# A change to a kernel

A Trainium2 kernel in Tile. Each change is traced through the code before it is run; then its result is given, and at the end why.

## The inputs

From the reference program:

~~~python
D_MODEL = 1024
BATCH = 1
SEQ = 1024
DEPTH = 1
PLE_DIM = 256
D_FF = 2816
CONV_CH = 512
CONV_K = 3
SSM_WIDTH = 512
SSM_GROUP = 16
SSM_GROUPS = SSM_WIDTH // SSM_GROUP
SSM_STATE = 64
ALPHA = (2.0 * DEPTH) ** 0.25
BETA = (8.0 * DEPTH) ** -0.25
LN_EPS = 1e-5
IN_COLS = 3 * CONV_CH + SSM_WIDTH + 2 * D_MODEL
kernel_name = "hybrid_conv_s5_macaron_deepnorm_block"
_first_inputs = setup_inputs
_narrow_inputs = setup_inputs
~~~

The reference program's inputs, by name, type and shape:

~~~text
x: float32 [1, 1024, 1024]
p: float32 [1, 1, 1024, 256]
ffn1_w_in: float32 [1, 1024, 5632]
ffn1_w_out: float32 [1, 2816, 1024]
ln1_g: float32 [1, 1024]
ln1_b: float32 [1, 1024]
mix_w_in: float32 [1, 1024, 4096]
conv_w: float32 [1, 3, 512]
conv_b: float32 [1, 512]
conv_w_out: float32 [1, 512, 1024]
ssm_lam_re: float32 [1, 32, 64]
ssm_lam_im: float32 [1, 32, 64]
ssm_log_step: float32 [1, 32]
ssm_b_re: float32 [1, 32, 64, 16]
ssm_b_im: float32 [1, 32, 64, 16]
ssm_c_re: float32 [1, 32, 16, 64]
ssm_c_im: float32 [1, 32, 16, 64]
ssm_d: float32 [1, 32, 16]
ssm_w_glu: float32 [1, 512, 2048]
mix_w_out: float32 [1, 1024, 1024]
ln2_g: float32 [1, 1024]
ln2_b: float32 [1, 1024]
ffn2_w_in: float32 [1, 1024, 5632]
ffn2_w_out: float32 [1, 2816, 1024]
ln3_g: float32 [1, 1024]
ln3_b: float32 [1, 1024]
ple_w_in: float32 [1, 256, 1024]
ple_w_gate: float32 [1, 1024, 1024]
ln4_g: float32 [1, 1024]
ln4_b: float32 [1, 1024]
~~~

## The kernel

This version passes the check below. Parts that the changes do not touch are left out, as marked.

~~~python
import math
from contextlib import ExitStack
import concourse.bass as bass
import concourse.tile as tile
from concourse import mybir
from concourse.masks import make_identity
F32 = mybir.dt.float32
F32R = mybir.dt.float32r
I32 = mybir.dt.int32
AF = mybir.ActivationFunctionType
ALU = mybir.AluOpType
P = 128
ALPHA = 2.0 ** 0.25
EPS = 1e-5
D = 1024
NT = 8
NK = 8
NFF = 22
MAGIC = 12582912.0
class Block:
    def __init__(self, ctx, tc):
        self.tc, self.nc = tc, tc.nc
        nc = self.nc
        self.bufs = dict(A8=14, Ws=7, Wh=3, Wl=3, H=4, O=4, T=6, E=3, pm=6, pt=2)
        self.sb = ctx.enter_context(tc.tile_pool(name="sb", bufs=1))
        self.ps = ctx.enter_context(tc.tile_pool(name="ps", bufs=1, space=bass.MemoryType.PSUM))
        self.dram = ctx.enter_context(tc.tile_pool(name="dram", bufs=1, space=bass.MemoryType.DRAM))
        self.region = None
        self.ident = self.c("ident", [P, P])
        make_identity(nc, self.ident)
    def open_region(self, name):
        self.close_region()
        self.region = ExitStack()
        self.rp = self.region.enter_context(self.tc.tile_pool(name=name, bufs=1))
    def close_region(self):
        if self.region is not None:
            self.region.close()
        self.region = None
    def r(self, tag, shape, bufs, dt=F32):
        return self.rp.tile(shape, dt, tag=tag, name=tag, bufs=bufs)
    def t(self, tag, shape, dt=F32, name=None):
        return self.sb.tile(shape, dt, tag=tag, name=name or tag, bufs=self.bufs[tag])
    def c(self, name, shape, dt=F32):
        return self.sb.tile(shape, dt, tag=name, name=name, bufs=1)
    def carve(self, tile_):
        used = [0]
        def take(shape, dt=F32):
            n = math.prod(shape[1:])
            v = tile_[0:shape[0], used[0]:used[0] + n]
            used[0] += n
            if dt != F32:
                v = v.bitcast(dt)
            if len(shape) == 3:
                v = v.rearrange("p (a b) -> p a b", b=shape[2])
            elif len(shape) == 4:
                v = v.rearrange("p (a b c) -> p a b c", b=shape[2], c=shape[3])
            return v
        return take
    def pm(self, shape=(P, 512)):
        return self.ps.tile(list(shape), F32, tag="pm", name="pm", bufs=self.bufs["pm"])
    def pt(self, shape=(P, 512)):
        return self.ps.tile(list(shape), F32, tag="pt", name="pt", bufs=self.bufs["pt"])
    def split(self, src, hi, lo, lo_eng=None):
        self.nc.scalar.copy(hi, src)
        (lo_eng or self.nc.vector).tensor_tensor(lo, src, hi.bitcast(F32), ALU.subtract)
    def stage(self, src, after=None):
        st = self.t("Ws", [P, 512])
        if after is not None:
            self.nc.gpsimd.tensor_copy(st[:, 0:1], after)
        self.nc.sync.dma_start(st, src)
        return st
    def split_w(self, st):
        wh, wl = self.t("Wh", [P, 512], F32R), self.t("Wl", [P, 512], F32R)
        self.split(st, wh, wl)
        return wh, wl
    def passes(self, ps, w, x, start):
        for k in range(4):
            sl = slice(k * P, (k + 1) * P)
            for i, (a, b) in enumerate(((0, 0), (0, 1), (1, 0))):
                self.nc.tensor.matmul(ps, w[a][:, sl], x[b](k), start=(start and k == 0 and i == 0),
                                      stop=(k == 3 and i == 2), skip_group_check=not start)
    def project(self, blocks, x, n_b):
        ps = [self.pm(), self.pm()]
        for kb in range(n_b):
            w = self.split_w(self.stage(blocks[kb]))
            for k in range(4):
                sl = slice(k * P, (k + 1) * P)
                for i, (a, b) in enumerate(((0, 0), (0, 1), (1, 0))):
                    for h in range(2):
                        self.nc.tensor.matmul(ps[h], w[a][:, sl], x(kb, h)[b](k),
                                              start=(kb == 0 and k == 0 and i == 0),
                                              stop=(kb == n_b - 1 and k == 3 and i == 2))
        return ps
    def load_row(self, src, hi, lo, after=None):
        for h in range(2):
            sl = slice(h * 512, (h + 1) * 512)
            self.split(self.stage(src[:, sl], after), hi[:, sl], lo[:, sl])
    def out_phase(self, hs, ws, acc, scale, bank, after=None):
        nc = self.nc
        n = len(hs)
        for s in range(NT):
            for dh in range(2):
                ps = bank()
                cols = slice(dh * 512, (dh + 1) * 512)
                for j in range(n):
                    (hh, hl), (wh, wl) = hs[j], ws[j]
                    for i, (a, b) in enumerate(((hh, wh), (hh, wl), (hl, wh))):
                        nc.tensor.matmul(ps, a[:, s * P:(s + 1) * P], b[:, cols],
                                         start=(j == 0 and i == 0), stop=(j == n - 1 and i == 2))
                nc.vector.scalar_tensor_tensor(acc[s][:, cols], ps, scale, acc[s][:, cols],
                                               ALU.mult, ALU.add)
            if after is not None:
                after(s)
    def normalize(self, acc):
        v = self.nc.vector
        def small(name, n, dt=F32):
            return self.sb.tile([P, n], dt, tag=name, name=name, bufs=2)
        st, mv = small("ln_st", 12), small("ln_mv", 2)
        for h in range(2):
            v.bn_stats(st[:, 6 * h:6 * h + 6], acc[:, h * 512:(h + 1) * 512])
        v.bn_aggr(mv, st.rearrange("p (a b) -> p a b", b=6))
        var, hv, y, t = (small(f"ln_{i}", 1) for i in "vhyt")
        v.tensor_scalar(var, mv[:, 1:2], EPS / ALPHA ** 2, None, ALU.add)
        v.tensor_scalar(hv, var, -0.5, None, ALU.mult)
        v.tensor_scalar(t.bitcast(I32), var.bitcast(I32), 1, None, ALU.logical_shift_right)
        v.tensor_scalar(y.bitcast(I32), t.bitcast(I32), -1, 0x5F3759DF, ALU.mult, ALU.add)
        for _ in range(4):
            v.scalar_tensor_tensor(t, y, hv, y, ALU.mult, ALU.mult)
            v.scalar_tensor_tensor(y, t, 1.5, y, ALU.add, ALU.mult)
        v.tensor_scalar(acc, acc, mv[:, 0:1], y, ALU.subtract, ALU.mult)
    def load_gb(self, g, b, name):
        gb = self.c(name, [P, 2, NK])
        self.nc.sync.dma_start(gb[:, 0, :], g)
        self.nc.sync.dma_start(gb[:, 1, :], b)
        return gb
    def features(self, t, gb, half, y):
        nc = self.nc
        ps = self.pt([P, 4, P])
        for k4 in range(4):
            k = half * 4 + k4
            nc.tensor.transpose(ps[:, k4, :], t[:, k * P:(k + 1) * P], self.ident)
        for k4 in range(4):
            k = half * 4 + k4
            nc.scalar.activation(y[:, k4, :], ps[:, k4, :], AF.Identity,
                                 bias=gb[:, 1, k:k + 1], scale=gb[:, 0, k:k + 1])
    def affine(self, acc, g, b):
        gps = self.nc.gpsimd
        for h in range(2):
            sl = slice(h * 512, (h + 1) * 512)
            gb = []
            for v in (g, b):
                tl = self.t("T", [P, 512], name="gb")
                gps.tensor_copy(tl[:, 0:1], acc[0][:, 0:1])
                self.nc.sync.dma_start(tl, v[sl].partition_broadcast(P))
                gb.append(tl)
            for s in range(NT):
                gps.tensor_tensor(acc[s][:, sl], acc[s][:, sl], gb[0], ALU.mult)
                gps.tensor_tensor(acc[s][:, sl], acc[s][:, sl], gb[1], ALU.add)
    def new_op(self, name):
        return self.t("A8", [P, 4, 512], F32R, name=name + "h"), self.t("A8", [P, 4, 512], F32R, name=name + "l")
    @staticmethod
    def op(pair):
        return (lambda k: pair[0][:, k, :]), (lambda k: pair[1][:, k, :])
    def plain_sink(self, blocks, gb):
        def sink(s, t):
            cols = slice((s % 4) * P, (s % 4 + 1) * P)
            for half in range(2):
                y = self.t("T", [P, 4, P])
                self.features(t, gb, half, y)
                hi, lo = blocks[half][s // 4]
                self.split(y, hi[:, :, cols], lo[:, :, cols])
        return sink
    def winograd_sink(self, xs, gb):
        kept = {}
        gps = self.nc.gpsimd
        def put(name, y, s):
            cols = slice((s % 4) * P, (s % 4 + 1) * P)
            hi, lo = xs[name]
            self.split(y, hi[:, :, cols], lo[:, :, cols])
        def sink(s, t):
            if s < 4:
                y = self.t("H", [P, 8, P], name="y")
                kept[s] = y
                for half in range(2):
                    self.features(t, gb, half, y[:, 4 * half:4 * half + 4])
                    put(("11", "21")[half], y[:, 4 * half:4 * half + 4], s)
                return
            b11, b21 = kept[s - 4][:, 0:4], kept[s - 4][:, 4:8]
            b12, b22 = self.t("T", [P, 4, P], name="b12"), self.t("T", [P, 4, P], name="b22")
            t1 = self.t("T", [P, 4, P], name="t1")
            self.features(t, gb, 0, b12)
            gps.tensor_tensor(t1, b12, b11, ALU.subtract)
            put("t1", t1, s)
            self.features(t, gb, 1, b22)
            put("22", b22, s)
            gps.tensor_tensor(b12, b22, b12, ALU.subtract)
            put("t3", b12, s)
            gps.tensor_tensor(t1, b22, t1, ALU.subtract)
            put("t2", t1, s)
            gps.tensor_tensor(t1, b21, t1, ALU.subtract)
            put("t4", t1, s)
        return sink
    def new_xs(self):
        return {n: self.new_op("x" + n) for n in ("11", "21", "t1", "t2", "t3", "22", "t4")}
    def first_operands(self, xT):
        nc = self.nc
        xs = self.new_xs()
        self.open_region("init")
        p = {}
        for n, kh, th in (("11", 0, 0), ("12", 0, 1), ("22", 1, 1), ("21", 1, 0)):
            for j in range(2):
                p[n, j] = self.r("xp", [P, 2, 512], 8)
                nc.sync.dma_start(p[n, j], xT[:, kh, th, 2 * j:2 * j + 2, :])
        def put(n, j, y):
            hi, lo = xs[n]
            self.split(y, hi[:, 2 * j:2 * j + 2], lo[:, 2 * j:2 * j + 2])
        tt = [self.t("H", [P, 2, 512], name="t1") for _ in range(2)]
        for j in range(2):
            put("11", j, p["11", j])
        for j in range(2):
            nc.gpsimd.tensor_tensor(tt[j], p["12", j], p["11", j], ALU.subtract)
            put("t1", j, tt[j])
        for j in range(2):
            nc.vector.tensor_tensor(tt[j], p["22", j], tt[j], ALU.subtract)
            put("t2", j, tt[j])
        for j in range(2):
            nc.gpsimd.tensor_tensor(p["12", j], p["22", j], p["12", j], ALU.subtract)
            put("t3", j, p["12", j])
        for j in range(2):
            put("21", j, p["21", j])
        for j in range(2):
            put("22", j, p["22", j])
        for j in range(2):
            nc.gpsimd.tensor_tensor(tt[j], p["21", j], tt[j], ALU.subtract)
            put("t4", j, tt[j])
        return xs
    def ffn(self, xs, w_in, w_out, acc, after):
        nc = self.nc
        gps, vec = nc.gpsimd, nc.vector
        def products(f):
            a11, a21, a22, a12 = (self.stage(w_in[i][kb]) for i, kb in
                                  ((f, 0), (NFF + f, 0), (NFF + f, 1), (f, 1)))
            b1, b3, b2, b4 = self.pm(), self.pm(), self.pm(), self.pm()
            def prod(ps, a, x, start=True):
                self.passes(ps, self.split_w(a), self.op(xs[x]), start)
            prod(b1, a11, "11")
            u2 = self.t("E", [P, 512], name="u2")
            nc.scalar.copy(u2, b1)
            s = self.t("Ws", [P, 512], name="s")
            gps.tensor_tensor(s, a21, a22, ALU.add)
            prod(b3, s, "t1")
            p5 = self.t("T", [P, 512], name="p5")
            nc.scalar.copy(p5, b3)
            gps.tensor_tensor(s, s, a11, ALU.subtract)
            prod(b2, s, "t2")
            vec.tensor_tensor(u2, b2, u2, ALU.add)
            gps.tensor_tensor(a21, a11, a21, ALU.subtract)
            prod(b4, a21, "t3")
            u3 = self.t("T", [P, 512], name="u3")
            vec.tensor_tensor(u3, b4, u2, ALU.add)
            gps.tensor_tensor(s, a12, s, ALU.subtract)
            prod(b1, a12, "21", start=False)
            g1 = self.t("E", [P, 512], name="g1")
            nc.scalar.activation(g1, b1, AF.Silu)
            prod(b3, s, "22", start=False)
            g2 = self.t("T", [P, 512], name="g2")
            vec.tensor_tensor(g2, b3, u2, ALU.add)
            nc.scalar.activation(g2, g2, AF.Silu)
            prod(b4, a22, "t4", start=False)
            vec.tensor_tensor(u2, b4, u2, ALU.add)
            gps.tensor_tensor(u3, u3, p5, ALU.add)
            vec.tensor_tensor(g1, g1, u2, ALU.mult)
            vec.tensor_tensor(g2, g2, u3, ALU.mult)
            return g1, g2
        def finish(gs):
            hh, hl = self.t("H", [P, D], F32R, name="hh"), self.t("H", [P, D], F32R, name="hl")
            for h in range(2):
                sl = slice(h * 512, (h + 1) * 512)
                self.split(gs[h], hh[:, sl], hl[:, sl])
            return hh, hl
        def load_out(f):
            wh, wl = self.t("O", [P, D], F32R, name="woh"), self.t("O", [P, D], F32R, name="wol")
            self.load_row(w_out[f * P:(f + 1) * P, :], wh, wl)
            return wh, wl
        prev = None
        for c in range(NFF // 2):
            hs, ws = [], []
            for j in range(2):
                f = 2 * c + j
                g = products(f)
                if j == 0 and prev is not None:
                    self.out_phase(*prev, acc, 0.5 / ALPHA, self.pt)
                hs.append(finish(g))
                ws.append(load_out(f))
            prev = (hs, ws)
        self.out_phase(*prev, acc, 0.5 / ALPHA, self.pm, after=after)
    def exp_small(self, out, x, n, tmp):
        nc = self.nc
        v = nc.vector
        xc, k, r, p, ki = (self.r1(f"{tmp}_{i}", [P, n], I32 if i == "ki" else F32)
                           for i in ("xc", "k", "r", "p", "ki"))
        v.tensor_scalar(xc, x, -88.0, 89.0, ALU.max, ALU.min)
        v.tensor_scalar(k, xc, 1.4426950408889634, MAGIC, ALU.mult, ALU.add)
        v.tensor_scalar(k, k, -MAGIC, None, ALU.add)
        v.scalar_tensor_tensor(r, k, -0.693359375, xc, ALU.mult, ALU.add)
        v.scalar_tensor_tensor(r, k, 2.12194440e-4, r, ALU.mult, ALU.add)
        v.tensor_scalar(p, r, 1.0 / 5040, None, ALU.mult)
        for c in (1.0 / 720, 1.0 / 120, 1.0 / 24, 1.0 / 6, 0.5, 1.0):
            v.scalar_tensor_tensor(p, p, c, r, ALU.add, ALU.mult)
        v.tensor_scalar(p, p, 1.0, None, ALU.add)
        v.tensor_scalar(k, k, 127.0, None, ALU.add)
        v.tensor_copy(ki, k)
        v.tensor_scalar(ki, ki, 23, None, ALU.logical_shift_left)
        v.tensor_tensor(out, p, ki.bitcast(F32), ALU.mult)
# ... lines 315 to 352 left out
    def r1(self, name, shape, dt=F32):
        return self.scratch(shape, dt)
    def cmul(self, v, outr, outi, ar, ai, br, bi, t0, t1):
        v.tensor_tensor(outr, ar, br, ALU.mult)
        v.tensor_tensor(t0, ai, bi, ALU.mult)
        v.tensor_tensor(outi, ar, bi, ALU.mult)
        v.tensor_tensor(t1, ai, br, ALU.mult)
        v.tensor_tensor(outr, outr, t0, ALU.subtract)
        v.tensor_tensor(outi, outi, t1, ALU.add)
    def ssm_params(self, prm, dsk):
        nc = self.nc
        v = nc.vector
        G = 16
# ... lines 366 to 413 left out
        v.tensor_tensor(u0, nr, lim, ALU.mult)
        v.tensor_tensor(qi, qi, u0, ALU.subtract)
        v.tensor_tensor(qi, qi, den, ALU.mult)
        self.s_q = (qr, qi)
    def ssm_quarter(self, q, uk, sT, prm):
        nc = self.nc
        gps, vec = nc.gpsimd, nc.vector
        g0 = 4 * q
        gs = slice(g0, g0 + 4)
        pw = [x[:, gs, :] for x in self.s_pw]
        B4 = [P, 4, 8, 16]
        take = self.carve(self.t("E", [P, 512], name="bc"))
        bc = take([P, 4, 64]).rearrange("p a (b c) -> p a b c", c=16)
        nc.sync.dma_start(bc, prm[:, q])
        cc = [bc[:, 2], bc[:, 3]]
        bbt = take([P, 2, 4, 16])
        t0, t1 = self.t("T", [P, 4, 16]), self.t("T", [P, 4, 16])
        self.cmul(gps, bbt[:, 0], bbt[:, 1], bc[:, 0], bc[:, 1],
                  *(x[:, gs].unsqueeze(2).broadcast_to([P, 4, 16]) for x in self.s_q), t0, t1)
        bb = [bbt[:, 0], bbt[:, 1]]
        def outer(dst, x, p0):
            xr, xi = (a.unsqueeze(2).broadcast_to(B4) for a in x)
            pr, pi = (a[:, :, p0:p0 + 8].unsqueeze(3).broadcast_to(B4) for a in pw)
            t0, t1 = self.t("T", B4), self.t("T", B4)
            self.cmul(gps, dst[:, 0], dst[:, 1], pr, pi, xr, xi, t0, t1)
        L = self.r("RR", [P, 2, 4, 8, 16], 3)
        outer(L, bb, 0)
        CP = self.r("RR", [P, 2, 4, 8, 16], 3)
# ... lines 442 to 449 left out
        for ri in range(2):
            gps.memset(bd[ri][0:64, :, 1], 0.0)
            gps.memset(bd[ri][64:128, :, 0], 0.0)
            for h in range(2):
                hp = slice(64 * h, 64 * h + 64)
                nc.scalar.mul(bd[ri][hp, :, h], CP[hp, ri], 1.0 if ri == 0 else -1.0)
        bbd = [self.t("T", [P, 4, 2, 16], name="bbd") for _ in range(2)]
        for ri in range(2):
            gps.memset(bbd[ri], 0.0)
            for h in range(2):
                hp = slice(64 * h, 64 * h + 64)
                nc.scalar.mul(bbd[ri][hp, :, h, :], bb[ri][hp], 1.0 if ri == 0 else -1.0)
                gd = self.dram.tile([8, 16, 240], F32, tag=f"gd{q}", name=f"gd{q}")
        gdv = gd.rearrange("(g h) j r -> (h j) g r", h=2)
        for g2 in range(0, 4, 2):
            gp = self.t("E", [32, 2, 15, 16], name="gp")
            gps.memset(gp[:, :, 0:7, :], 0.0)
            for g in (g2, g2 + 1):
                ps = self.pt([P, 512])[0:32, 0:128]
                lts = [b[:, g].rearrange("p a b -> p (a b)") for b in bbd]
                for ri in range(2):
# ... lines 471 to 483 left out
        z = [self.sb.tile([P, 2, 4, 1], F32, tag="rz", name="rz", bufs=3)]
# ... lines 485 to 488 left out
        while m < P:
# ... lines 490 to 494 left out
            if m < P:
                zn = self.sb.tile([P, 2, 4, 1], F32, tag="rz", name="rz", bufs=3)
                self.cmul(gps, zn[:, 0], zn[:, 1], zr, zi, zr, zi, t0[:, :, 0:1], t1[:, :, 0:1])
                z.append(zn)
        rho = self.t("T", [P, 4, P], name="rho")
        gps.tensor_copy(rho, self.s_rho[:, gs].unsqueeze(2).broadcast_to([P, 4, P]))
        gps.memset(rho[:, :, 0:1], 0.0)
        ub = self.t("O", [P, 8, P], name="ub")
        for h in range(2):
            ps = self.pt([P, 4, P])
            for g in range(4):
                nc.tensor.transpose(ps[:, g, :], uk[:, 4 * h + g].rearrange("p a b -> p (a b)"), self.ident)
            nc.scalar.copy(ub[:, 4 * h:4 * h + 4, :], ps)
        w = []
        for ri in range(2):
            ps = self.pt([P, 4, P])
            for g in range(4):
                for h in range(2):
                    nc.tensor.matmul(ps[64 * h:64 * h + 64, g, :], Bst[:, ri, g, 64 * h:64 * h + 64],
                                     ub[:, 2 * g + h, :], start=True, stop=True)
            w.append(ps)
        e = self.r("RR", [P, 2, 4, P], 3)
# ... lines 517 to 528 left out
        X = self.r("RR", [P, 2, 4, P], 3)
        gps.memset(X[:, :, :, 0:1], 0.0)
        n = P - 1
        ta, tb = self.t("T", [P, 4, P]), self.t("T", [P, 4, P])
        self.cmul(vec, X[:, 0, :, 1:], X[:, 1, :, 1:], vs[:, 0, :, :n], vs[:, 1, :, :n],
                  c[:, :, :n], s[:, :, :n], ta[:, :, :n], tb[:, :, :n])
        sg = self.t("O", [P, 8, 8, 16], name="sg")
        for b in range(2):
            ps = self.pt([P, 2, 256])
            for j in range(2):
                g = 2 * b + j
                for h in range(2):
                    o = ps[:, j, 128 * h:128 * h + 128]
                    nc.tensor.matmul(o, ub[:, 2 * g + h, :], Tm[:, 2 * g + h, :], start=True, stop=False)
                    for ri in range(2):
                        nc.tensor.matmul(o, X[:, ri, g, :], bd[ri][:, g, h].rearrange("p a b -> p (a b)"),
                                         start=False, stop=(ri == 1))
            for j in range(2):
                nc.scalar.activation(
                    sg[:, :, 4 * b + 2 * j:4 * b + 2 * j + 2, :].rearrange("p s g i -> p g s i"),
                    ps[:, j].rearrange("p (g s i) -> p g s i", g=2, s=8), AF.Gelu_apprx_tanh)
        if q < 2:
            st = self.t("A8", [P, 2, D], F32R, name="sT")
            hi, lo = st[:, 0, :], st[:, 1, :]
        else:
            hi, lo = self.t("H", [P, D], F32R, name="sTh"), self.t("H", [P, D], F32R, name="sTl")
        for h in range(2):
            ps = self.pt([P, 4, P])
            for s4 in range(4):
                nc.tensor.transpose(ps[:, s4, :], sg[:, 4 * h + s4].rearrange("p a b -> p (a b)"), self.ident)
            sl = slice(h * 512, (h + 1) * 512)
            pf = ps.rearrange("p a b -> p (a b)")
            self.split(pf, hi[:, sl], lo[:, sl])
        sT.append((hi, lo))
    def mixer(self, xb, a, spill):
# ... lines 564 to 573 left out
        uk = [self.t("H", [P, 8, 8, 16], name=f"uk{i}") for i in range(4)]
        for s in range(NT):
            ps = self.pm()
            cols = slice((s % 4) * P, (s % 4 + 1) * P)
            for k in range(NK):
                w, xx = self.op(wsu[k // 4]), x(k // 4, s // 4)
                for i, (p, q) in enumerate(((0, 0), (0, 1), (1, 0))):
                    nc.tensor.matmul(ps, xx[p](k % 4)[:, cols], w[q](k % 4),
                                     start=(k == 0 and i == 0), stop=(k == NK - 1 and i == 2))
            for q in range(4):
                nc.scalar.copy(uk[q][:, :, 7 - s, :],
                               ps[:, q * P:(q + 1) * P].rearrange("p (g j) -> p g j", j=16))
        self.ssm_params(a["ssm_prm"], a["ssm_dsk"])
        sT, qT, m1d, gs = [], [], [], []
        def conv_tile(ct):
            cc = self.project(a["w_mix"][4 + ct], x, 2)
            v = self.t("O", [P, NT, P], name="v")
            for h in range(2):
                nc.scalar.copy(v[:, 4 * h:4 * h + 4].rearrange("p a b -> p (a b)"), cc[h])
            ch = self.project(a["w_mix"][8 + ct], x, 2)
            for h in range(2):
                vv = v[:, 4 * h:4 * h + 4].rearrange("p a b -> p (a b)")
                nc.vector.tensor_tensor(vv, ch[h], vv, ALU.mult)
            wrap = self.sb.tile([P, 2, P], F32, tag="wrap", name="wrap", bufs=1)
            nc.vector.memset(wrap[:, :, 0:1], 0.0)
            nc.vector.tensor_copy(wrap[:, :, 1:P], v[:, 6:8, 0:P - 1])
            cb = self.project(a["w_mix"][ct], x, 2)
            qt = self.t("A8", [P, 2, D], F32R, name="qT")
            w = [self.cw[:, ct, i:i + 1] for i in range(4)]
            for h in range(2):
                z = self.t("T", [P, 4, P], name="z")
                nc.scalar.activation(z, v[:, 4 * h:4 * h + 4], AF.Identity, bias=w[3], scale=w[2])
                for lag in (1, 2):
                    tap = w[2 - lag]
                    if h == 0:
                        nc.vector.scalar_tensor_tensor(z[:, 0:lag], wrap[:, 2 - lag:2], tap, z[:, 0:lag],
                                                       ALU.mult, ALU.add)
                        nc.vector.scalar_tensor_tensor(z[:, lag:4], v[:, 0:4 - lag], tap, z[:, lag:4],
                                                       ALU.mult, ALU.add)
                    else:
                        nc.vector.scalar_tensor_tensor(z, v[:, 4 - lag:8 - lag], tap, z, ALU.mult, ALU.add)
                zf = z.rearrange("p a b -> p (a b)")
                nc.vector.tensor_tensor(zf, cb[h], zf, ALU.mult)
                self.split(zf, qt[:, 0, halves[h]], qt[:, 1, halves[h]])
            qT.append((qt[:, 0, :], qt[:, 1, :]))
        for ct in range(4):
            conv_tile(ct)
            self.ssm_quarter(ct, uk[ct], sT, a["ssm_bc"])
        for dt in range(8):
            gc = self.project(a["w_mix"][16 + dt], x, 2)
            yc = self.project(a["w_co"][dt], rows(qT), 1)
            md = self.dram.tile([P, D], F32, tag=f"m1_{dt}", name=f"m1_{dt}")
            for h in range(2):
                g = self.t("T", [P, 512], name="gc")
                nc.scalar.activation(g, gc[h], AF.Sigmoid)
                nc.vector.tensor_tensor(g, yc[h], g, ALU.mult)
                nc.sync.dma_start(md[:, halves[h]], g)
            m1d.append(md)
        self.open_region("res2")
        for dt in range(8):
            ps = self.project(a["w_mix"][24 + dt], x, 2)
            g = self.r("acc", [P, D], NT)
            for h in range(2):
                nc.scalar.activation(g[:, halves[h]], ps[h], AF.Sigmoid)
            gs.append(g)
        merged, wout = [], {}
        def out_row(dt, hi, lo):
            self.load_row(a["mix_w_out"][dt * P:(dt + 1) * P, :], hi, lo, after=gs[7][:, 0:1])
            wout[dt] = (hi, lo)
        for dt in range(8):
            ga = self.project(a["w_glu"][dt], rows(sT), 1)
            gb = self.project(a["w_glu"][8 + dt], rows(sT), 1)
            mt = self.t("A8", [P, 2, D], F32R, name="mt")
            for h in range(2):
                m1 = self.stage(m1d[dt][:, halves[h]])
                sg = self.t("T", [P, 512], name="sg")
                nc.scalar.activation(sg, gb[h], AF.Sigmoid)
                nc.vector.tensor_tensor(sg, ga[h], sg, ALU.mult)
                nc.gpsimd.tensor_tensor(sg, sg, gs[dt][:, halves[h]], ALU.mult)
                nc.gpsimd.tensor_tensor(sg, sg, m1, ALU.add)
                self.split(sg, mt[:, 0, halves[h]], mt[:, 1, halves[h]])
            merged.append((mt[:, 0, :], mt[:, 1, :]))
            if dt < 4:
                wt = self.t("A8", [P, 2, D], F32R, name="wt")
                out_row((7, 0, 1, 2)[dt], wt[:, 0, :], wt[:, 1, :])
        acc = []
        for s in range(NT):
            r = self.r("acc", [P, D], NT)
            nc.gpsimd.tensor_copy(r[:, 0:1], merged[s][0][:, 0:1].bitcast(F32))
            nc.sync.dma_start(r, spill[s])
            acc.append(r)
        for tag, dts in (("H", (3, 4)), ("O", (5, 6))):
            for dt in dts:
                out_row(dt, self.t(tag, [P, D], F32R, name="wt"), self.t(tag, [P, D], F32R, name="wt"))
        for chunk in ((7, 0, 1, 2, 3, 4), (5, 6)):
            args = ([merged[i] for i in chunk], [wout[i] for i in chunk], acc, 1.0 / ALPHA, self.pm)
            if chunk[0] == 7:
                self.out_phase(*args)
        return acc, args
    def run(self, a, out):
        nc = self.nc
        xs = self.first_operands(a["xT"])
        self.eye32 = self.c("eye32", [32, 16])
        nc.vector.tensor_tensor(self.eye32, self.ident[0:32, 0:16], self.ident[0:32, 16:32], ALU.add)
        self.cw = self.c("convw", [P, 4, 4])
        nc.sync.dma_start(self.cw, a["convw"])
        gbT = [self.load_gb(a[f"ln{i}_gT"], a[f"ln{i}_bT"], f"gbT{i}") for i in (1, 2, 3)]
        self.open_region("res")
        acc = []
        for s in range(NT):
            r = self.r("acc", [P, D], NT)
            nc.sync.dma_start(r, a["x_tok"][:, s, :])
            acc.append(r)
        def then(acc, make, sink):
            state = {}
            def after(s):
                if s == 0:
                    state["x"] = make()
                    state["sink"] = sink(state["x"])
                self.normalize(acc[s])
                state["sink"](s, acc[s])
            return state, after
        plain = lambda: [[self.new_op("x") for _ in range(2)] for _ in range(2)]
        state, after = then(acc, plain, lambda x: self.plain_sink(x, gbT[0]))
        self.ffn(xs, a["ffn1_w_in"], a["ffn1_w_out"], acc, after)
        self.affine(acc, a["ln1_g"], a["ln1_b"])
        spill = []
        for s in range(NT):
            sp = self.dram.tile([P, D], F32, tag=f"x1_{s}", name=f"x1_{s}")
            nc.sync.dma_start(sp, acc[s])
            spill.append(sp)
        acc, last = self.mixer(state["x"], a, spill)
        state, after = then(acc, self.new_xs, lambda x: self.winograd_sink(x, gbT[1]))
        self.out_phase(*last, after=after)
        self.affine(acc, a["ln2_g"], a["ln2_b"])
        state2, after = then(acc, plain, lambda x: self.plain_sink(x, gbT[2]))
        self.ffn(state["x"], a["ffn2_w_in"], a["ffn2_w_out"], acc, after)
        self.affine(acc, a["ln3_g"], a["ln3_b"])
        xb = state2["x"]
        wg = [[None] * NK for _ in range(2)]
        ops = [self.new_op("wg") for _ in range(2)]
        wp = [self.t("A8", [P, 2, D], F32R, name="wp") for _ in range(2)]
        def load_wg(dh, k, hi, lo):
            self.split(self.stage(a["ple_w_gate"][k * P:(k + 1) * P, dh * 512:(dh + 1) * 512]), hi, lo)
            wg[dh][k] = (hi, lo)
        for k in range(NK):
            load_wg(0, k, ops[k // 4][0][:, k % 4, :], ops[k // 4][1][:, k % 4, :])
        for k in range(2):
            self.load_row(a["ple_w_in"][k * P:(k + 1) * P, :], wp[0][:, k, :], wp[1][:, k, :])
        for k in range(0, NK, 2):
            hi, lo = self.t("H", [P, 2, 512], F32R, name="wgh"), self.t("O", [P, 2, 512], F32R, name="wgl")
            for j in range(2):
                load_wg(1, k + j, hi[:, j, :], lo[:, j, :])
        gb4 = []
        for v in ("ln4_g", "ln4_b"):
            for h in range(2):
                tl = self.t("Ws", [P, 512], name="gb4")
                nc.gpsimd.tensor_copy(tl[:, 0:1], xb[1][1][1][:, 3, 511:512].bitcast(F32))
                nc.sync.dma_start(tl, a[v][h * 512:(h + 1) * 512].partition_broadcast(P))
                gb4.append(tl)
        for s in range(NT):
            cols = slice((s % 4) * P, (s % 4 + 1) * P)
            if s % 2 == 0:
                pp = self.split_w(self.stage(a["pT"][:, s // 2]))
            pcol = lambda k: slice((2 * (s % 2) + k) * P, (2 * (s % 2) + k + 1) * P)
            for dh in range(2):
                sl = slice(dh * 512, (dh + 1) * 512)
# ... lines 741 to 747 left out
                for k in range(2):
                    for i, (p, q) in enumerate(((0, 0), (0, 1), (1, 0))):
                        nc.tensor.matmul(pe, pp[p][:, pcol(k)], wp[q][:, k, sl], start=(k == 0 and i == 0),
                                         stop=(k == 1 and i == 2))
                sg = self.t("T", [P, 512], name="sg")
                nc.scalar.activation(sg, pg, AF.Sigmoid)
                nc.vector.tensor_tensor(sg, pe, sg, ALU.mult)
                nc.vector.scalar_tensor_tensor(acc[s][:, sl], sg, 1.0 / ALPHA, acc[s][:, sl], ALU.mult, ALU.add)
            self.normalize(acc[s])
            for dh in range(2):
                sl = slice(dh * 512, (dh + 1) * 512)
                nc.vector.tensor_tensor(acc[s][:, sl], acc[s][:, sl], gb4[dh], ALU.mult)
                nc.vector.tensor_tensor(acc[s][:, sl], acc[s][:, sl], gb4[2 + dh], ALU.add)
                nc.sync.dma_start(out[:, s, sl], acc[s][:, sl])
        self.close_region()
_LAYOUT = [
    "x_tok", "xT", "pT", "ffn1_w_in", "ffn1_w_out", "w_mix", "w_su", "convw", "w_co", "ssm_prm", "ssm_bc", "ssm_dsk",
    "w_glu", "mix_w_out", "ffn2_w_in", "ffn2_w_out", "ple_w_in", "ple_w_gate",
    "ln1_g", "ln1_b", "ln2_g", "ln2_b", "ln3_g", "ln3_b", "ln4_g", "ln4_b",
    "ln1_gT", "ln1_bT", "ln2_gT", "ln2_bT", "ln3_gT", "ln3_bT",
]
def lay_out(np, i):
    def blocks(w):
        k, n = w.shape
        return w.reshape(k // 512, 4, P, n // P, P).transpose(3, 0, 2, 1, 4).reshape(n // P, k // 512, P, 512)
# ... lines 773 to 803 left out
def kernel(**inputs):
# ... lines 805 to 809 left out
    aps = {n: nc.dram_tensor(f"in_{n}", v.shape, mybir.dt.from_np(v.dtype), kind="ExternalInput").ap()
           for n, v in data.items()}
    out = nc.dram_tensor("out_0", (P, NT, D), F32, kind="ExternalOutput").ap()
# ... lines 813 to 817 left out
~~~

## The check

Each version is built for the chip and then run in the instruction-level simulator with its race detector on. The run must end, and the outputs must be finite and agree with the reference within bounds. A version can fail by a data race, a semaphore race, a deadlock, NaN or inf, wrong values, a read of memory that it has not written, or a refusal by the build. The simulator fills memory that was never written with NaN and refuses most reads of bytes that still belong to an earlier tile. Tile gives a tile its slot at its first write; tiles of one tag take their slots in the order in which the code first writes them, while other ready work may be reordered; a deadlock over slots is found when the kernel is built.

## Change 1, to the kernel above

~~~diff
--- before.py
+++ after.py
@@ -124,10 +124,11 @@
         v.tensor_scalar(hv, var, -0.5, None, ALU.mult)
         v.tensor_scalar(t.bitcast(I32), var.bitcast(I32), 1, None, ALU.logical_shift_right)
         v.tensor_scalar(y.bitcast(I32), t.bitcast(I32), -1, 0x5F3759DF, ALU.mult, ALU.add)
-        for _ in range(4):
+        for _ in range(3):
             v.scalar_tensor_tensor(t, y, hv, y, ALU.mult, ALU.mult)
             v.scalar_tensor_tensor(y, t, 1.5, y, ALU.add, ALU.mult)
-        v.tensor_scalar(acc, acc, mv[:, 0:1], y, ALU.subtract, ALU.mult)
+        v.scalar_tensor_tensor(t, mv[:, 0:1], -1.0, y, ALU.mult, ALU.mult)
+        self.nc.scalar.activation(acc, acc, AF.Identity, bias=t, scale=y)
     def load_gb(self, g, b, name):
         gb = self.c(name, [P, 2, NK])
         self.nc.sync.dma_start(gb[:, 0, :], g)
@@ -168,7 +169,7 @@
                 y = self.t("T", [P, 4, P])
                 self.features(t, gb, half, y)
                 hi, lo = blocks[half][s // 4]
-                self.split(y, hi[:, :, cols], lo[:, :, cols])
+                self.split(y, hi[:, :, cols], lo[:, :, cols], self.nc.gpsimd)
         return sink
     def winograd_sink(self, xs, gb):
         kept = {}
@@ -202,44 +203,52 @@
         return sink
     def new_xs(self):
         return {n: self.new_op("x" + n) for n in ("11", "21", "t1", "t2", "t3", "22", "t4")}
-    def first_operands(self, xT):
+    def first_operands(self, xT, w_in):
         nc = self.nc
         xs = self.new_xs()
         self.open_region("init")
-        p = {}
-        for n, kh, th in (("11", 0, 0), ("12", 0, 1), ("22", 1, 1), ("21", 1, 0)):
+        p, w = {}, {}
+        for item in ("11", (0, 0), "21", (0, 1), "12", (NFF, 0), (NFF, 1), "22"):
+            if isinstance(item, tuple):
+                w[item] = self.stage(w_in[item[0]][item[1]])
+                continue
+            kh, th = int(item[0]) - 1, int(item[1]) - 1
             for j in range(2):
-                p[n, j] = self.r("xp", [P, 2, 512], 8)
-                nc.sync.dma_start(p[n, j], xT[:, kh, th, 2 * j:2 * j + 2, :])
+                p[item, j] = self.r("xp", [P, 2, 512], 8)
+                nc.sync.dma_start(p[item, j], xT[:, kh, th, 2 * j:2 * j + 2, :])
         def put(n, j, y):
             hi, lo = xs[n]
             self.split(y, hi[:, 2 * j:2 * j + 2], lo[:, 2 * j:2 * j + 2])
         tt = [self.t("H", [P, 2, 512], name="t1") for _ in range(2)]
+        eng = (nc.vector, nc.gpsimd)
         for j in range(2):
             put("11", j, p["11", j])
         for j in range(2):
-            nc.gpsimd.tensor_tensor(tt[j], p["12", j], p["11", j], ALU.subtract)
+            put("21", j, p["21", j])
+        for j in range(2):
+            eng[j].tensor_tensor(tt[j], p["12", j], p["11", j], ALU.subtract)
             put("t1", j, tt[j])
         for j in range(2):
-            nc.vector.tensor_tensor(tt[j], p["22", j], tt[j], ALU.subtract)
+            eng[j].tensor_tensor(tt[j], p["22", j], tt[j], ALU.subtract)
             put("t2", j, tt[j])
         for j in range(2):
-            nc.gpsimd.tensor_tensor(p["12", j], p["22", j], p["12", j], ALU.subtract)
+            eng[j].tensor_tensor(p["12", j], p["22", j], p["12", j], ALU.subtract)
             put("t3", j, p["12", j])
-        for j in range(2):
-            put("21", j, p["21", j])
         for j in range(2):
             put("22", j, p["22", j])
         for j in range(2):
-            nc.gpsimd.tensor_tensor(tt[j], p["21", j], tt[j], ALU.subtract)
+            eng[j].tensor_tensor(tt[j], p["21", j], tt[j], ALU.subtract)
             put("t4", j, tt[j])
-        return xs
-    def ffn(self, xs, w_in, w_out, acc, after):
+        return xs, [w[0, 0], w[NFF, 0], w[NFF, 1], w[0, 1]]
+    def ffn(self, xs, w_in, w_out, acc, before_out, after, staged=None):
         nc = self.nc
         gps, vec = nc.gpsimd, nc.vector
         def products(f):
-            a11, a21, a22, a12 = (self.stage(w_in[i][kb]) for i, kb in
-                                  ((f, 0), (NFF + f, 0), (NFF + f, 1), (f, 1)))
+            if f == 0 and staged is not None:
+                a11, a21, a22, a12 = staged
+            else:
+                a11, a21, a22, a12 = (self.stage(w_in[i][kb]) for i, kb in
+                                      ((f, 0), (NFF + f, 0), (NFF + f, 1), (f, 1)))
             b1, b3, b2, b4 = self.pm(), self.pm(), self.pm(), self.pm()
             def prod(ps, a, x, start=True):
                 self.passes(ps, self.split_w(a), self.op(xs[x]), start)
@@ -292,6 +301,8 @@
                     self.out_phase(*prev, acc, 0.5 / ALPHA, self.pt)
                 hs.append(finish(g))
                 ws.append(load_out(f))
+                if f == 0:
+                    acc = before_out()
             prev = (hs, ws)
         self.out_phase(*prev, acc, 0.5 / ALPHA, self.pm, after=after)
     def exp_small(self, out, x, n, tmp):
@@ -532,7 +543,7 @@
         ta, tb = self.t("T", [P, 4, P]), self.t("T", [P, 4, P])
         self.cmul(vec, X[:, 0, :, 1:], X[:, 1, :, 1:], vs[:, 0, :, :n], vs[:, 1, :, :n],
                   c[:, :, :n], s[:, :, :n], ta[:, :, :n], tb[:, :, :n])
-        sg = self.t("O", [P, 8, 8, 16], name="sg")
+        sg = self.t("H", [P, 8, 8, 16], name="sg")
         for b in range(2):
             ps = self.pt([P, 2, 256])
             for j in range(2):
@@ -551,7 +562,7 @@
             st = self.t("A8", [P, 2, D], F32R, name="sT")
             hi, lo = st[:, 0, :], st[:, 1, :]
         else:
-            hi, lo = self.t("H", [P, D], F32R, name="sTh"), self.t("H", [P, D], F32R, name="sTl")
+            hi, lo = self.t("O", [P, D], F32R, name="sTh"), self.t("O", [P, D], F32R, name="sTl")
         for h in range(2):
             ps = self.pt([P, 4, P])
             for s4 in range(4):
@@ -587,7 +598,7 @@
         sT, qT, m1d, gs = [], [], [], []
         def conv_tile(ct):
             cc = self.project(a["w_mix"][4 + ct], x, 2)
-            v = self.t("O", [P, NT, P], name="v")
+            v = self.t("H", [P, NT, P], name="v")
             for h in range(2):
                 nc.scalar.copy(v[:, 4 * h:4 * h + 4].rearrange("p a b -> p (a b)"), cc[h])
             ch = self.project(a["w_mix"][8 + ct], x, 2)
@@ -655,35 +666,38 @@
             merged.append((mt[:, 0, :], mt[:, 1, :]))
             if dt < 4:
                 wt = self.t("A8", [P, 2, D], F32R, name="wt")
-                out_row((7, 0, 1, 2)[dt], wt[:, 0, :], wt[:, 1, :])
+                out_row((6, 0, 1, 2)[dt], wt[:, 0, :], wt[:, 1, :])
         acc = []
         for s in range(NT):
             r = self.r("acc", [P, D], NT)
             nc.gpsimd.tensor_copy(r[:, 0:1], merged[s][0][:, 0:1].bitcast(F32))
             nc.sync.dma_start(r, spill[s])
             acc.append(r)
-        for tag, dts in (("H", (3, 4)), ("O", (5, 6))):
+        for tag, dts in (("H", (3, 7)), ("O", (4, 5))):
             for dt in dts:
                 out_row(dt, self.t(tag, [P, D], F32R, name="wt"), self.t(tag, [P, D], F32R, name="wt"))
-        for chunk in ((7, 0, 1, 2, 3, 4), (5, 6)):
+        for chunk in ((6, 0, 1, 2, 3, 7), (4, 5)):
             args = ([merged[i] for i in chunk], [wout[i] for i in chunk], acc, 1.0 / ALPHA, self.pm)
-            if chunk[0] == 7:
+            if len(chunk) == 6:
                 self.out_phase(*args)
         return acc, args
     def run(self, a, out):
         nc = self.nc
-        xs = self.first_operands(a["xT"])
-        self.eye32 = self.c("eye32", [32, 16])
-        nc.vector.tensor_tensor(self.eye32, self.ident[0:32, 0:16], self.ident[0:32, 16:32], ALU.add)
-        self.cw = self.c("convw", [P, 4, 4])
-        nc.sync.dma_start(self.cw, a["convw"])
-        gbT = [self.load_gb(a[f"ln{i}_gT"], a[f"ln{i}_bT"], f"gbT{i}") for i in (1, 2, 3)]
-        self.open_region("res")
-        acc = []
-        for s in range(NT):
-            r = self.r("acc", [P, D], NT)
-            nc.sync.dma_start(r, a["x_tok"][:, s, :])
-            acc.append(r)
+        xs, staged = self.first_operands(a["xT"], a["ffn1_w_in"])
+        gbT, acc = [], []
+        def start():
+            self.open_region("res")
+            for s in range(NT):
+                r = self.r("acc", [P, D], NT)
+                nc.sync.dma_start(r, a["x_tok"][:, s, :])
+                acc.append(r)
+            self.eye32 = self.c("eye32", [32, 16])
+            nc.vector.tensor_tensor(self.eye32, self.ident[0:32, 0:16], self.ident[0:32, 16:32], ALU.add)
+            self.cw = self.c("convw", [P, 4, 4])
+            nc.sync.dma_start(self.cw, a["convw"])
+            for i in (1, 2, 3):
+                gbT.append(self.load_gb(a[f"ln{i}_gT"], a[f"ln{i}_bT"], f"gbT{i}"))
+            return acc
         def then(acc, make, sink):
             state = {}
             def after(s):
@@ -695,20 +709,22 @@
             return state, after
         plain = lambda: [[self.new_op("x") for _ in range(2)] for _ in range(2)]
         state, after = then(acc, plain, lambda x: self.plain_sink(x, gbT[0]))
-        self.ffn(xs, a["ffn1_w_in"], a["ffn1_w_out"], acc, after)
+        self.ffn(xs, a["ffn1_w_in"], a["ffn1_w_out"], acc, start, after, staged)
         self.affine(acc, a["ln1_g"], a["ln1_b"])
         spill = []
         for s in range(NT):
             sp = self.dram.tile([P, D], F32, tag=f"x1_{s}", name=f"x1_{s}")
             nc.sync.dma_start(sp, acc[s])
             spill.append(sp)
-        acc, last = self.mixer(state["x"], a, spill)
-        state, after = then(acc, self.new_xs, lambda x: self.winograd_sink(x, gbT[1]))
+        acc2, last = self.mixer(state["x"], a, spill)
+        state, after = then(acc2, self.new_xs, lambda x: self.winograd_sink(x, gbT[1]))
         self.out_phase(*last, after=after)
-        self.affine(acc, a["ln2_g"], a["ln2_b"])
-        state2, after = then(acc, plain, lambda x: self.plain_sink(x, gbT[2]))
-        self.ffn(state["x"], a["ffn2_w_in"], a["ffn2_w_out"], acc, after)
-        self.affine(acc, a["ln3_g"], a["ln3_b"])
+        state2, after = then(acc2, plain, lambda x: self.plain_sink(x, gbT[2]))
+        def residual():
+            self.affine(acc2, a["ln2_g"], a["ln2_b"])
+            return acc2
+        self.ffn(state["x"], a["ffn2_w_in"], a["ffn2_w_out"], acc2, residual, after)
+        self.affine(acc2, a["ln3_g"], a["ln3_b"])
         xb = state2["x"]
         wg = [[None] * NK for _ in range(2)]
         ops = [self.new_op("wg") for _ in range(2)]
@@ -752,13 +768,13 @@
                 sg = self.t("T", [P, 512], name="sg")
                 nc.scalar.activation(sg, pg, AF.Sigmoid)
                 nc.vector.tensor_tensor(sg, pe, sg, ALU.mult)
-                nc.vector.scalar_tensor_tensor(acc[s][:, sl], sg, 1.0 / ALPHA, acc[s][:, sl], ALU.mult, ALU.add)
-            self.normalize(acc[s])
+                nc.vector.scalar_tensor_tensor(acc2[s][:, sl], sg, 1.0 / ALPHA, acc2[s][:, sl], ALU.mult, ALU.add)
+            self.normalize(acc2[s])
             for dh in range(2):
                 sl = slice(dh * 512, (dh + 1) * 512)
-                nc.vector.tensor_tensor(acc[s][:, sl], acc[s][:, sl], gb4[dh], ALU.mult)
-                nc.vector.tensor_tensor(acc[s][:, sl], acc[s][:, sl], gb4[2 + dh], ALU.add)
-                nc.sync.dma_start(out[:, s, sl], acc[s][:, sl])
+                nc.vector.tensor_tensor(acc2[s][:, sl], acc2[s][:, sl], gb4[dh], ALU.mult)
+                nc.vector.tensor_tensor(acc2[s][:, sl], acc2[s][:, sl], gb4[2 + dh], ALU.add)
+                nc.sync.dma_start(out[:, s, sl], acc2[s][:, sl])
         self.close_region()
 _LAYOUT = [
     "x_tok", "xT", "pT", "ffn1_w_in", "ffn1_w_out", "w_mix", "w_su", "convw", "w_co", "ssm_prm", "ssm_bc", "ssm_dsk",
~~~

### Trace

1. Hunks in order.
- `normalize`: 3 Newton trips, not 4; the last apply becomes a VectorE write of `t` and a ScalarE `activation` on `acc`.
- `plain_sink`: the `lo` subtract moves to GpSimd, F32R output in A8.
- `first_operands`: four Ws tiles staged between the `xp` loads; puts reordered; `eng[j]`.
- `ffn`: `staged` for f=0; `before_out()` after `load_out(0)`.
- `ssm_quarter`: `sg` O→H; `sTh`, `sTl` H→O.
- `conv_tile`: `v` O→H.
- `mixer` tail: first `out_row` 7→6; H rows (3,7), O rows (4,5); chunks regrouped.
- `run`: `start` and `residual` closures; `acc2`.

2. `normalize`. `t = (mv0 * -1) * y`, then `acc*y + t` = (acc − mean)·y, the old value. The Trainium skill, "ScalarE: Activation LUTs", allows scale and bias as [128,1] pointer operands. Both `t` and `y` are written by VectorE in the lines just above. The seed passes through an fp32 ALU, a relative loss near 2^-24 on the integer, small against the seed error of about 3.4e-2. Each trip gives 1.5e²: 1.7e-3, 4.6e-6, 3e-11. Three trips reach fp32 precision. The VectorE neighbours have SBUF inputs all starting at partition 0.

3. `plain_sink`. `y` is a T tile written by `features`, `hi` and `lo` are A8 tiles: all SBUF, so GpSimd touches no PSUM. Can GpSimd write an F32R output? The Trainium skill does not say for compute operations. This stays an open refusal risk.

4. `first_operands`. "21" gives kh=1, th=0 and "12" gives kh=0, th=1, matching the old tuples. Eight `xp` tiles, 8 slots. The return order `w[0,0], w[NFF,0], w[NFF,1], w[0,1]` matches a11, a21, a22, a12. Ws: 4 staged + `s` + 2 in `load_row` = 7 of 7. `tt[0]` on VectorE and `tt[1]` on GpSimd are separate tiles. `p["12"]` is overwritten after the t1 line has read it.

5. `start`. `open_region("res")` closes "init" after f=0; every reader of `xp` is in `first_operands`, earlier in the code. `acc` is filled in place, so `then` and `affine` see the same list. The first `out_phase` comes at f=2, after `start()` at f=0. `gbT[0]` is read at `after(0)`, after the appends; `cw` and `eye32` are read in the mixer.

6. Mixer tag H, 4 slots. `uk[0..3]` take all four; `hh`/`hl` of ffn1 are released by the last `out_phase`. Can `v(0)`, the fifth H tile, get a slot? It needs a released `uk`. `uk[0]` is read only by the transposes `nc.tensor.transpose(ps[:, g, :], uk[:, 4 * h + g]...)` in `ssm_quarter(0)`, which the code writes after `conv_tile(0)`. So quarter 0 must run as far as those transposes with `v(0)` unwritten. Reordering of ready work allows this only if no tag orders those transposes behind conv work that needs `v(0)`.

7. What the `uk[0]` transposes need: pt slots. Tiles of one tag are first written in code order, so every earlier pt tile in quarter 0 must be written first. pt has 2 slots. Earlier pt tiles in the printed lines: `ps = self.pt([P, 512])[0:32, 0:128]`, four of them (g=0..3), inside the `for g2` loop whose body ends in lines left out (471 to 483). `conv_tile` itself uses only pm, so the pt tag alone puts no conv tile ahead.

8. Do those pt tiles depend on a T tile? The printed line `lts = [b[:, g].rearrange(...) for b in bbd]` follows the `ps` allocation and precedes `for ri in range(2)`, whose body is left out. `bbd` are T tiles: `self.t("T", [P, 4, 2, 16], name="bbd")`. The matmul writing `ps` is not printed; the printed lines show `lts` built from `bbd` for that loop and used in no printed line.

9. T order. `conv_tile(0)` writes `z = self.t("T", [P, 4, P], name="z")` for h=0 and h=1, first write `nc.scalar.activation(z, v[:, 4 * h:4 * h + 4], ...)`, which reads `v(0)`. In code order the T tiles are z(h0), z(h1), then quarter 0's `t0, t1`, the `outer` temporaries, `bbd`. So `t0` cannot be first written before z(h0), and z(h0) waits on `v(0)`. `bbt` comes from `cmul(gps, bbt..., t0, t1)`; `bbd` reads `bb`, a view of `bbt`. Everything in quarter 0 built on `bbt` or `bbd` waits on `v(0)`.

10. The cycle. `v(0)` needs an H slot. A slot needs some `uk[q]` released. `uk[0]` needs its two pt tiles written, h=0 and h=1. Those come in pt order after the four `[0:32, 0:128]` tiles. Those are fed from `bbd`. `bbd` comes in T order after `z`. `z` reads `v(0)`. `uk[1..3]` are read by transposes still later in pt order, so they give no way out. In the passing code `v` sat in O, with `v`, `ub`, `sg` taking 3 of 4, and the fifth H tile was `sTh` at q=2, after `uk[0]` and `uk[1]` were read. The change brings the fifth H tile ahead of the first release. One link, `ps` written from `lts`, lies in lines left out; the other links are printed. Lines 564 to 573 of `mixer` are left out too; no printed line frees a `uk` earlier.

11. Tail of the mixer, tag O. After the change O holds sTh2, sTl2, sTh3, sTl3 at most, with `ub(3)` released by the q=3 matmuls: ub3, sTh2, sTl2 and sTh3 make 4, and sTl3 takes the slot of ub3, whose readers precede `sg`. These sT tiles are released by the last `w_glu` project, before rows 4 and 5 load. H rows (3,7) take 4 slots once `v` and `sg` are gone. Chunks (6,0,1,2,3,7) and (4,5) cover 0..7 once each, and `wout` has keys 6,0,1,2,3,7,4,5. At `after(0..3)` `winograd_sink` takes 4 H tiles; rows 3 and 7 are in the first chunk and released. A8: `new_xs` needs 14 while `merged[4]` and `merged[5]` live until s=7 of the last phase; the old code held two likewise, `merged[5]` and `merged[6]`. The x11 and x21 pairs need 4 slots for s<4; from s=4 ten more are written, against 12 free, so two wait for the s=7 matmuls, which need only pm banks freed by VectorE. That wait ends.

12. `residual`. `affine(acc2, ln2)` now runs at f=0 of ffn2, after all `after(s)` sinks read `acc2[s]` and before `out_phase` at f=2 adds into it. It takes two T tiles per half; p5, u3, g2 of f=0 are released by `finish`. Values unchanged. The renames to `acc2` are complete in the printed lines; lines 741 to 747 are left out.

13. Weighing. The slot cycle of step 10 holds on every schedule and is found when the kernel is built: H is full of `uk`, `v(0)` blocks `z`, `z` blocks the T tiles of quarter 0, and those stand before the pt tiles that would free `uk[0]`. The GpSimd F32R write is only a possible refusal; a stale `acc` in the unseen lines is possible and would come later. The forecast is a deadlock over slots.

Verdict before the run: it deadlocks (chance of passing: 10 in 100).

### Result

The version deadlocked.

~~~text
DeadlockException: Deadlock detected!
Tile wrap_6601 (needed by I-6602, InstMemset from kernel.py::609) is waiting for a slot of tag 'wrap' (without tag= or offset=, a tile's tag is its name) of pool 'sb' (bufs=1); all of that tag's slots are held by wrap_6078.
Tile gp_6240 (needed by I-6241, InstMemset from kernel.py::477) is waiting for a slot of tag 'E' of pool 'sb' (bufs=3); all of that tag's slots are held by bc_6160, gp_6223, prm_5827.
Tile v_6011 (needed by I-6012, InstTensorCopy from kernel.py::603) is waiting for a slot of tag 'H' of pool 'sb' (bufs=4); all of that tag's slots are held by uk0_5590, uk1_5591, uk2_5592, uk3_5593.
Tile pm_6472 (needed by I-6480, InstMatmult from kernel.py::90) is waiting for a slot of tag 'pm' (without tag= or offset=, a tile's tag is its name) of pool 'ps' (bufs=6); all of that tag's slots are held by pm_5949, pm_5950, pm_6014, pm_6015, pm_6081, pm_6082.
Tile Wh_6571 (needed by I-6573, InstTensorCopy from kernel.py::64) is waiting for a slot of tag 'Wh' (without tag= or offset=, a tile's tag is its name) of pool 'sb' (bufs=3); all of that tag's slots are held by Wh_6476, Wh_6506, Wh_6541.
Tile Ws_7129 (needed by I-7130, InstDMACopy from kernel.py::70) is waiting for a slot of tag 'Ws' (without tag= or offset=, a tile's tag is its name) of pool 'sb' (bufs=7); all of that tag's slots are held by Ws_6569, Ws_6606, Ws_6636, Ws_6997, Ws_7027, Ws_7062, Ws_7092.
If the tiles on a line above must be live at the same time, raise bufs= for their tag or give some of them another tag.
  line 829, in kernel: with tile.TileContext(nc) as tc, ExitStack() as ctx:
~~~

## Trying a fix

Steps 6 to 10 found this: `v_6011` is `v(0)`, waiting for tag H, whose four slots `uk0_5590` to `uk3_5593` hold. The hunk moving `v` from O to H set it off. A repair must give `v` a slot outside H; O served it before.

~~~diff
--- before.py
+++ after.py
@@ -599,5 +599,5 @@
         def conv_tile(ct):
             cc = self.project(a["w_mix"][4 + ct], x, 2)
-            v = self.t("H", [P, NT, P], name="v")
+            v = self.t("O", [P, NT, P], name="v")
             for h in range(2):
                 nc.scalar.copy(v[:, 4 * h:4 * h + 4].rearrange("p a b -> p (a b)"), cc[h])
~~~

With `v` in O, `z` no longer waits for a `uk` tile, and quarter 0 can reach the transposes that free `uk[0]`; `sg` comes after them. In O, `v` ends with its `conv_tile`. Quarter 3 then holds `sTh2`, `sTl2` and `ub3`, leaving one slot. If a left-out line keeps two more O tiles there, such as `bd`, a second slot deadlock shows. That risk and the GpSimd F32R write make the forecast a guarded pass. Chance of passing: 56 in 100.

The patched version passed the check.

The run confirms that moving `v` back to O cures the deadlock for the check; the patched version was not run on a chip. It gives up only `v`'s move to H. A slot outside H was not the only possible repair, as the forecast's "must" has it: code that writes the transposes reading `uk[0]` ahead of `conv_tile(0)` would free a slot of H for `v(0)`. `sg` stays there and needs no mending, since it follows the reads of `uk[0]`. The forecast's two further `bd` tiles in O were a guess at left-out lines; the pass shows no second slot deadlock, but not where `bd` lies.

## Why change 1 failed

The deciding rule comes from the check's description: tiles of one tag are first written in code order, so a tile can wait for a release that stands behind its own readers. What protected these lines before the change was `v` in O: the next H tile in the printed lines, `sTh` at q=2, came after `uk[0]` and `uk[1]` were read.

On a chip. The build stops while the instructions are being ordered, so no program exists and nothing reaches a chip.

The trace in hindsight. Steps 6, 9 and 10 decided it. Steps 7, 8 and 10 rested on left-out lines for the `bbd`-to-`ps` link; the deadlock and the pass agree with that link, but neither prints it.

Step 11 is false in "whose readers precede `sg`": the b=1 matmuls read `ub` after the b=0 activations first write `sg`. They do precede the write of `sTl`, so the count holds.

The patched version keeps the GpSimd F32R subtract, the `acc2` renames and the regrouped chunks, and it passed. So the refusal risk in step 3 and the stale `acc` risk in step 13 did not come about in this check, and the A8 wait in step 11 ends.

To carry over. When a tile moves to a tag whose slots are already full, find the last uses that could free one of those slots. Then follow each back through the data it needs and the first-write order of every tag on the way, to see whether it waits on the moved tile.
